# A change to a kernel

A Trainium2 kernel in raw Bass. Each change is traced through the code before it is run; then its result is given, and at the end why.

## The inputs

From the reference program:

~~~python
D_MODEL = 1024
BATCH = 1
SEQ = 1024
DEPTH = 1
GRID_W = 64
NA_HEAD_DIM = 64
NA_WIDTH = D_MODEL // 2
NA_HEADS = NA_WIDTH // NA_HEAD_DIM
NA_WIN_ROWS = 8
NA_WIN_COLS = 16
LRU_WIDTH = D_MODEL // 2
LRU_BLOCKS = 8
LRU_BLOCK_W = LRU_WIDTH // LRU_BLOCKS
LRU_C = 8.0
CONV_W = 4
FNET_WIDTH = D_MODEL // 2
FNET_GROUPS = 4
FNET_GROUP_W = FNET_WIDTH // FNET_GROUPS
N_BRANCH = 3
IN_COLS = 3 * NA_WIDTH + 2 * LRU_WIDTH + FNET_WIDTH
N_EXPERTS = 32
N_EXPERT_GROUPS = 8
EXPERTS_PER_GROUP = N_EXPERTS // N_EXPERT_GROUPS
TOP_K = 2
D_EXPERT = D_MODEL // 2
MOE_BLOCK = 128
EPS = 1e-6
kernel_name = "hybrid_na_rglru_fnet_moe_encoder"
_drawn_inputs = setup_inputs
def setup_inputs(seed: int = 0) -> dict:
    key = jax.random.key(seed)
    ks = jax.random.split(key, 32)
    L, D = DEPTH, D_MODEL
    f32 = jnp.float32
    def nrm(k, shape, fan_in, s=1.0):
        return jax.random.normal(k, shape, f32) * (s * fan_in ** -0.5)
    def small(k, shape, s=0.02):
        return jax.random.normal(k, shape, f32) * s
    u_lam = jax.random.uniform(ks[16], (L, 2, LRU_WIDTH), f32, minval=0.9, maxval=0.999)
    a_lam = u_lam ** (1.0 / LRU_C)
    lru_lambda = jnp.log(a_lam) - jnp.log1p(-a_lam)
    return {
        "x": jax.random.normal(ks[0], (BATCH, SEQ, D), f32),
        "c": jax.random.normal(ks[1], (BATCH, D), f32),
        "ada_w": nrm(ks[2], (L, D, 6 * D), D, 0.5),
        "ada_b": small(ks[3], (L, 6 * D)),
        "norm_mix_g": 1.0 + small(ks[4], (L, D), 0.05),
        "norm_ffn_g": 1.0 + small(ks[5], (L, D), 0.05),
        "w_in": nrm(ks[6], (L, D, IN_COLS), D),
        "w_branch_gate": nrm(ks[7], (L, D, N_BRANCH * D), D),
        "b_branch_gate": small(ks[8], (L, N_BRANCH * D)),
        "na_rpb": small(ks[9], (L, NA_HEADS, 2 * NA_WIN_ROWS - 1, 2 * NA_WIN_COLS - 1), 0.1),
        "lru_conv_w": nrm(ks[10], (L, CONV_W, LRU_WIDTH), CONV_W),
        "lru_conv_b": small(ks[11], (L, LRU_WIDTH)),
        "lru_w_r": nrm(ks[12], (L, 2, LRU_BLOCKS, LRU_BLOCK_W, LRU_BLOCK_W), LRU_BLOCK_W),
        "lru_b_r": small(ks[13], (L, 2, LRU_WIDTH)),
        "lru_w_i": nrm(ks[14], (L, 2, LRU_BLOCKS, LRU_BLOCK_W, LRU_BLOCK_W), LRU_BLOCK_W),
        "lru_b_i": small(ks[15], (L, 2, LRU_WIDTH)),
        "lru_lambda": lru_lambda,
        "w_proj_na": nrm(ks[17], (L, NA_WIDTH, D), NA_WIDTH),
        "w_proj_lru": nrm(ks[18], (L, LRU_WIDTH, D), LRU_WIDTH),
        "w_proj_fnet": nrm(ks[19], (L, FNET_WIDTH, D), FNET_WIDTH),
        "w_out": nrm(ks[20], (L, D, D), D),
        "w_router": nrm(ks[21], (D, N_EXPERTS), D),
        "router_bias": small(ks[22], (N_EXPERTS,), 0.01),
        "w_exp_gate": nrm(ks[23], (L, N_EXPERTS, D, D_EXPERT), D),
        "w_exp_up": nrm(ks[24], (L, N_EXPERTS, D, D_EXPERT), D),
        "w_exp_down": nrm(ks[25], (L, N_EXPERTS, D_EXPERT, D), D_EXPERT),
        "final_g": 1.0 + small(ks[26], (D,), 0.05),
    }
def setup_inputs(seed=0):
    import zlib
    import numpy as np
    out = dict(_drawn_inputs(seed))
    spreads = {}
    factors = {'b_branch_gate': 5.615, 'na_rpb': 7.632, 'lru_b_r': 29.321, 'lru_b_i': 8.0}
    for name, (base, spread) in spreads.items():
        noise = np.random.default_rng([zlib.crc32(name.encode()), seed]).standard_normal(out[name].shape)
        drawn = base * np.exp(spread * noise) if base else spread * noise
        out[name] = __import__('jax').numpy.asarray(drawn.astype(out[name].dtype))
    for name, factor in factors.items():
        out[name] = (out[name] * factor).astype(out[name].dtype)
    return out
~~~

## The kernel

This version passes the check below. Parts that the changes do not touch are left out, as marked.

~~~python
import concourse.bass as bass
from concourse import mybir
from contextlib import ExitStack
import numpy as np
D = 1024
T = 1024
P = 128
TT = T // P
KC = D // P
HALF = 512
GRID_W, ROWS = 64, 16
DH = 64
# ... lines 13 to 21 left out
CBLK = GRID_W // QC
# ... lines 23 to 25 left out
KINDS = 3
SETS = ROWS // QR * KINDS
# ... lines 28 to 30 left out
BC = BW // P
GROUPS = 4
NE, NG, EPG = 32, 8, 4
FE = 512
FC = FE // P
CAP = 32
SHIFT = 5
PAIR = 2 * CAP
NPAIR = 2048 // PAIR + NE
LIST = 2 * NPAIR + 2
RING = 10
QT = D // 4
EPS = 1e-6
NEG = -1e30
YBUF = 4
QUAD = 32
class Chain:
    def __init__(self, eng, sem):
        self.eng, self.sem, self.n, self.dyn = eng, sem, 0, None
    def mark(self, ins):
        ins.then_inc(self.sem, 1)
        self.n += 1
    def sync(self):
        self.eng.wait_ge(self.sem, self.n if self.dyn is None else self.dyn + self.n)
# ... lines 55 to 58 left out
        self.base, self.per, self.dyn = self.n, per, turn * per
# ... lines 60 to 77 left out
def build(nc, x, c, ada_w, ada_b, norm_mix_g, norm_ffn_g, w_in, w_branch_gate, b_branch_gate,
# ... lines 79 to 82 left out
    f32, f32r, i32, bf16 = mybir.dt.float32, mybir.dt.float32r, mybir.dt.int32, mybir.dt.bfloat16
    ALU, ACT, AX = mybir.AluOpType, mybir.ActivationFunctionType, mybir.AxisListType
    ADD, SUB, MUL = ALU.add, ALU.subtract, ALU.mult
    ctx = ExitStack()
    with ctx:
        ctx.enter_context(nc.allow_non_contiguous_dma("small parameter vectors are laid channel-major"))
        base = (nc.sbuf_base + 63) // 64 * 64
        def at(name, kb, shape, dt=f32):
            return nc.alloc_sbuf_tensor_at(name, shape, dt, offset=base + int(kb * 1024))
        def sem(name):
            return ctx.enter_context(nc.semaphore(name))
        xn = at("xn", 96, [P, TT, D])
        ada = [at(f"ada{i}", kb, [P, KC // 2, D]) for i, kb in enumerate((128, 144, 80))]
# ... lines 96 to 101 left out
        u_full = [at(f"u_full{i}", kb, [P, HALF]) for i, kb in enumerate((64, 66, 76, 78))]
# ... lines 103 to 126 left out
        t_a, t_b, t_c, t_d = (at(f"t_{n}", 64 + 4 * i, [P, T]) for i, n in enumerate("abcd"))
# ... lines 128 to 138 left out
        br_hi = [at(f"br_hi{i}", kb, [P, BC, T], f32r) for i, kb in enumerate((64, 112, 96))]
# ... lines 140 to 156 left out
        wr = at("wr", 202, [P, KC, NE])
        w_exp = [at(f"w_exp{r}", kb, [P, KC * FE]) for r, kb in enumerate((128, 144, 160, 80, 96, 112, 32, 48, 64, 176))]
        xg = [at(f"xg{h}", 192 + h, [P, QT]) for h in range(2)]
        xT = [at(f"xT{h}", 194 + h, [P, 2, P]) for h in range(2)]
# ... lines 161 to 167 stand in the diff
        gffn_b = at("gffn_b", 180, [P, D])
        fing = at("fing", 184, [P, D])
        res = [at(f"res{i}", 112 + 4 * i, [P, D]) for i in range(2)]
        junk2 = at("junk2", 120, [P, D])
        NM = ["score", "sel", "hit", "wgt", "rank", "slot", "ta", "tb"]
        dd = {n: at("r_" + n, 176 + i, [P, TT, NE]) for i, n in enumerate(NM)}
# ... lines 174 to 176 left out
        before = at("before", 186, [P, P])
        rbias = at("rbias", 186.5, [P, NE])
        cnt = at("cnt", 186.75, [P, 4, NE + 1])
        pairt = at("pairt", 187.5, [P, 8, TT, NG])
        slot_f = at("slot_f", 189.5, [P, 2, TT])
        slot_t = at("slot_t", 189.75, [P, 2, TT], i32)
# ... lines 183 to 188 stand in the diff
            for s in shape[1:]:
                n *= s
            t = at(name, cur[0], shape, dt)
            cur[0] += (n * 4 + 31) // 32 * 32 / 1024
            assert base + cur[0] * 1024 <= nc.sbuf_usable_end, name
            return t
        ident = small("ident", [P, P])
        cvec = small("cvec", [P, KC])
        cact = small("cact", [P, KC])
        ms = small("ms", [P, TT])
        rstd = small("rstd", [P, TT])
        mod_b = small("mod_b", [P, 2, KC])
        norm_g = small("norm_g", [P, KC])
        modv = small("modv", [P, 2, KC])
        u_scale = small("u_scale", [P, KC])
        nmax = small("nmax", [P, 2, 2])
        rsum = small("rsum", [P, 2, 2])
        rinv = small("rinv", [P, 2, 2])
        rowmask = small("rowmask", [P, 2, 2 * KR])
        conv_w = small("conv_w", [P, 4, BC])
        conv_b = small("conv_b", [P, BC])
        lru_b = small("lru_b", [P, 4, BC])
        lam = small("lam", [P, 2, BC])
        lam_t = small("lam_t", [P, 4, 2, BC])
        decay = small("decay", [P, 2, BC])
        decay2 = small("decay2", [P, 2, BC])
        ones_f = small("ones_f", [P, 1])
        bg = small("bg", [P, 3 * KC])
        ms2 = small("ms2", [P, TT])
        rstd2 = small("rstd2", [P, TT])
        tok_cur = small("tok_cur", [P, 2], i32)
        tok = small("tok", [P, TT], i32)
        quarter = small("quarter", [P, 1], i32)
        quarter_f = small("quarter_f", [P, 1])
# ... lines 223 to 235 stand in the diff
        ld_const, ld_small = sem("ld_const"), sem("ld_small")
        ld_x = [sem(f"ld_x{t}") for t in range(TT)]
        ld_ada = [sem(f"ld_ada{i}") for i in range(3)]
        ada_used = sem("ada_used")
# ... lines 240 to 256 left out
        pr_ps, gated = sem("pr_ps"), sem("gated")
        ld_wo = [sem(f"ld_wo{h}") for h in range(2)]
        wo_hi_ready, wo_ready, m_hi_ready, m_ready = (sem(n) for n in ("wo_hi_ready", "wo_ready", "m_hi_ready", "m_ready"))
        ld_gmix = sem("ld_gmix")
# ... lines 261 to 269 stand in the diff
        ld_xg, gu_ps, y_ps, st_y = ([sem(f"e_{n}{h}") for h in range(2)] for n in ("ld_xg", "gu_ps", "y_ps", "st_y"))
        xg_ps, xT_ready, silu_ready, act_ready, ht_ps, actT_ready, y_evac = (
            sem("e_" + n) for n in ("xg_ps", "xT", "silu", "act", "ht_ps", "actT", "y_evac"))
# ... lines 273 to 293 left out
        FILL = [[(kind, hp + 1) for kind in (V, K, Q)] for hp in range(PAIRS - 1)] + [[(YR, ch) for ch in range(1, BC)]]
# ... lines 295 to 298 left out
        XBANK = [4, 7, 0, 1]
        MM = 24
        HF = [slice(0, HALF), slice(HALF, T)]
        SHARE = 2 * MM * PER // UNITS
        SBANK, TBANK, YBANK = (0, 2), (3, 4), 7
# ... lines 304 to 314 left out
        def hold(eng):
            eng.sem_inc(held, 1)
        block = ctx.enter_context(nc.Block())
        @block.sync
        def _(sp):
            def load_job(k, kind, ch):
                if k >= 2:
                    sp.wait_ge(w_split, k - 1)
                cols = slice(kind * BW + ch * P, kind * BW + (ch + 1) * P)
# ... lines 324 to 345 left out
            src = bass.AP(d_rpb, 0, [[PADR * PADC, HEADS], [1, QC], [1, run]])
            sp.dma_start(skew[:].rearrange("p a b -> p (a b)")[:, 0:run], src).then_inc(ld_skew, 16)
            def store_table():
                sp.wait_ge(table_set, 1)
                for kind in range(KINDS):
                    dst = bass.AP(d_table, kind * QC * PADR * KW, [[KINDS * QC * PADR * KW, HEADS], [PADR * KW, QC], [1, PADR * KW]])
                    sp.dma_start(dst, table[:, kind].rearrange("p a b -> p (a b)")).then_inc(st_table, 16)
            def load_bias(n):
                if n >= 3:
                    sp.wait_ge(s_biased, 2 * (last_unit(n - 3) + 1))
                hp, half, kind = n // SETS, n // KINDS % 2, n % KINDS
                for side in range(2):
                    first = (((2 * hp + side) * KINDS + kind) * QC * PADR + 4 * (1 - half)) * KW
# ... lines 359 to 361 left out
            for g, w in enumerate((lru_w_r, lru_w_i)):
# ... lines 363 to 401 left out
            for b in range(3):
# ... lines 403 to 405 left out
                with sp.Fori(0, KC // 2) as two:
                    for s in range(2):
# ... lines 408 to 411 left out
                        sp.dma_start(w_raw[0][:], w_bg_v[:, :, bass.ds(dc * P + BRANCH[b], P)]).then_inc(ld_w[s], 16)
# ... lines 413 to 415 left out
                        sp.dma_start(w_pr[:], proj_v[b][:, :, bass.ds(dc * P, P)]).then_inc(ld_pr, 16)
# ... lines 417 to 427 left out
            wr_g, wr_vg = wr[:].rearrange("p c (g e) -> p c g e", e=EPG), wr_v.rearrange("p c (g e) -> p c g e", e=EPG)
            for g in range(NG):
# ... lines 430 to 433 left out
            for t in range(TT):
                if t == TT - 1:
                    sp.wait_ge(mo_ps, 2 * TT)
                    sp.dma_start(before[:], k_before).then_inc(ld_rt, 16)
                    for g in range(NG):
                        src = router_bias[EPG * group_at(g):EPG * group_at(g) + EPG].partition_broadcast(P)
                        sp.dma_start(rbias[:, EPG * g:EPG * (g + 1)], src).then_inc(ld_rt, 16)
# ... lines 441 to 443 left out
                sp.dma_start(u2_d[:, t, :], u2[:, t, :]).then_inc(st_u2, 16)
            for w in "gud":
                load_expert(1, w)
            sp.wait_ge(st_u2, 16 * TT)
# ... lines 448 to 457 stand in the diff
                sp.wait_ge(y_ps[1] if m % 3 == 2 else gu_ps[1], used[m // 3 + 1])
            for m in range(RING - 1, 3 * NE):
                if m >= RING:
# ... lines 461 to 471 left out
            sp.wait_ge(st_u2, 16 * TT)
        @block.gpsimd
        def _(pool):
            ch = Chain(pool, ch_pool)
            pool.sem_inc(pr_split, 1)
            for dst, src in [(conv_w[:, j, :], chunked(lru_conv_w[0, j])) for j in range(4)] + [
                    (conv_b[:], chunked(lru_conv_b[0])), (bg[:], chunked(b_branch_gate[0]))] + [
# ... lines 479 to 487 stand in the diff
                if wait_half is not None:
                    pool.wait_ge(job_half, wait_half)
                hold(pool)
                raw = w_raw[par] if raw is None else raw
                ch(pool.tensor_copy(w_hi[par][:], raw[:]))
                pool.tensor_tensor(w_lo[par][:], raw[:], w_hi[par][:].bitcast(f32), SUB).then_inc(w_split, 1)
# ... lines 494 to 499 left out
            for n in range(1, 2 * KC, 2):
                kc, th = n % KC, n // KC
                pool.wait_ge(u_hi_ready, n + 1)
                pool.tensor_tensor(u_lo[:, kc, HF[th]], u_full[n % 4][:], u_hi[:, kc, HF[th]].bitcast(f32), SUB).then_inc(u_lo_odd, 1)
            def build_table():
                pool.wait_ge(ld_skew, 32)
                pool.wait_ge(xt_ps, 2 * KC)
                for kind in range(KINDS):
                    c0 = QC - 8 * kind
                    mask = colmask[:, kind, :].unsqueeze(1).to_broadcast([P, PADR, KW])
                    ins = pool.tensor_tensor(table[:, kind], skew[:, :, c0:c0 + KW], mask, ADD)
                    if kind == KINDS - 1:
                        ins.then_inc(table_set, 1)
                    else:
                        ch.mark(ins)
            def mask_bias(n):
                pool.wait_ge(ld_bias[n % 3], 32 * (n // 3 + 1))
                b3 = bias[:, n % 3].rearrange("p h (r c) -> p (h r) c", c=KW)
                rows = rowmask[:, n // KINDS % 2, :].unsqueeze(2).to_broadcast([P, 2 * KR, KW])
# ... lines 519 to 524 left out
            for h in range(2):
                rows = d_y[NE * PAIR + spare * h:NE * PAIR + spare * (h + 1), :].rearrange("(p k) (a n) -> p (k a) n", p=P, n=2 * P)
                pool.dma_start(rows, zero_row[:].unsqueeze(1).to_broadcast([P, spare * D // P // (2 * P), 2 * P])).then_inc(st_y[h], 16)
# ... lines 528 to 553 left out
            for b in range(3):
                with pool.Fori(0, KC // 2) as two:
                    ch.enter(two, 4)
                    for s in range(2):
# ... lines 558 to 562 left out
                        hold(pool)
                        ch(pool.tensor_copy(w_pr_hi[s][:], w_pr[:]))
                        pool.tensor_tensor(w_pr_lo[s][:], w_pr[:], w_pr_hi[s][:].bitcast(f32), SUB).then_inc(pr_split, 1)
                    ch.leave(KC // 2)
# ... lines 567 to 578 stand in the diff
            def gather_rows(h):
                pool.indirect_dma_start(out=xg[h][:], out_offset=None, in_=u2_rows,
                                        in_offset=bass.IndirectOffsetOnAxis(ap=tok_cur[:, h:h + 1], axis=0)).then_inc(ld_xg[h], 16)
            pool.tensor_copy(tok_cur[:], tokl[:, 0:2]).then_inc(tok_ready, 1)
            pool.wait_ge(tok_ready, 1)
            for h in range(2):
                gather_rows(h)
            def next_gathers(p):
# ... lines 587 to 589 left out
                pool.tensor_copy(tok_cur[:], tokl[:, bass.ds(p * 2, 2)]).then_inc(tok_ready, 1)
                pool.wait_ge(tok_ready, p + 1)
# ... lines 592 to 595 left out
            def store_outputs(p):
                for h in range(2):
                    pool.wait_ge(y_evac, p * 2 + (h + 2))
                    hold(pool)
                    rows = d_y[bass.ds(p * PAIR + (h * CAP - PAIR), CAP), :].rearrange("t (n m) -> n t m", n=4)
# ... lines 601 to 609 left out
            for t in range(TT):
                if t >= YBUF:
                    pool.wait_ge(fin_ready_x, t - YBUF + 1)
                for k, y in enumerate((y0, y1)):
                    pool.indirect_dma_start(out=y[t % YBUF][:], out_offset=None, in_=d_y,
                                            in_offset=bass.IndirectOffsetOnAxis(ap=pair_s[:, k, t:t + 1], axis=0)).then_inc(ld_y[t % YBUF], 16)
        @block.tensor
        def _(pe):
            for s_, n_ in ((pr_ps, PR_PRIME), (acc_ps, 1), (gu_ps[1], 1), (y_ps[1], 1), (xg_ps, 1), (ht_ps, 1)):
                pe.sem_inc(s_, n_)
            def mod_vector(v):
                for h in range(2):
                    b = 2 * v + h
                    pe.wait_ge(ld_ada[b % 3], 16 * (b // 3 + 1))
                    for i in range(KC // 2):
                        kc = h * (KC // 2) + i
                        for j in range(P // QUAD):
                            last = pe.matmul(ps[QUAD * j:QUAD * (j + 1), 2 * v, 0:2 * P], crep[:, kc, :],
                                             ada[b % 3][:, i, 2 * P * j:2 * P * (j + 1)], start=(kc == 0), stop=(kc == KC - 1))
                    last.then_inc(ada_used, 1)
            pe.wait_ge(crep_ready, 1)
            def x_features(n):
# ... lines 632 to 635 left out
                for i in range(4):
                    src = xn[:, 4 * th + i, :].rearrange("p (q c) -> p c q", c=KC)[:, kc, :]
                    last = pe.transpose(ps[:, XBANK[n % 4], i * P:(i + 1) * P], src, ident[:])
                last.then_inc(xt_ps, 1)
# ... lines 640 to 662 left out
            def transpose_v(g):
                for c in range(CBLK):
                    src = vT[:, c, 4 * g:4 * g + 4, :].rearrange("p r k -> p (r k)")
                    last = pe.transpose(ps[:, 1, c * P:(c + 1) * P], src, ident[:])
                last.then_inc(vt_ps, 1)
# ... lines 668 to 677 left out
            def lru_gates(cc, d):
# ... lines 679 to 684 left out
                for g in range(2):
                    for h in range(2):
                        last = pe.matmul(ps[:, 2 * g + h, :], bd[:, (2 * g + d) * BC + cc, :], xc[:, HF[h]], start=True, stop=True)
                last.then_inc(lru_ps, 1)
            def channel_dft(g, part):
# ... lines 690 to 697 left out
                for i in range(TT // 2):
                    t = part * (TT // 2) + i
                    last = pe.matmul(ps[:, (4, 7)[i // 2], (i % 2) * 2 * P:(i % 2 + 1) * 2 * P], lx[:, 2, g, t * P:(t + 1) * P], chan[:],
                                     start=True, stop=True)
                last.then_inc(z_ps, 1)
            def position_dft(g):
# ... lines 704 to 711 left out
                for t in range(TT // 2):
                    last = pe.matmul(ps[:, 7, 0:1], z[:, 0, t, 0:P], t_nyq[:, t:t + 1], start=(t == 0), stop=(t == TT // 2 - 1))
                last.then_inc(f_ps, 1)
# ... lines 715 to 726 left out
            def scores(u):
# ... lines 728 to 731 left out
                for h in range(2):
                    own = slice(DH * h, DH * (h + 1))
                    keys = cells(kT[own, hp % 2])[:, 4 * half:4 * half + KR, COL0[c]:COL0[c] + KW]
                    pe.matmul(ps[:, SBANK[h], 0:KEYS], qT[own, hp % 2, half, c, :], keys, start=True, stop=True).then_inc(s_ps, 1)
# ... lines 736 to 749 left out
            def pair(hp):
# ... lines 751 to 756 left out
                for r in range(UNITS):
# ... lines 758 to 762 left out
                    for h in range(2):
                        pe.wait_ge(p_ready, 2 * u + h + 1)
                        for i in range(KT):
                            last = pe.transpose(ps[:, TBANK[h], i * P:(i + 1) * P], prob[:, u % 2, h, i * P:(i + 1) * P], ident[:])
                        last.then_inc(pt_ps, 1)
# ... lines 768 to 771 left out
                    cols = slice(u % 2 * P, (u % 2 + 1) * P)
                    for i in range(KT):
                        for h in range(2):
                            own = slice(DH * h, DH * (h + 1))
                            last = pe.matmul(ps[own, YBANK, cols], vtok[:, hp % 2, (half + i) * CBLK + c, own], probT[:, h, i, :],
                                             start=(i == 0), stop=(i == KT - 1))
                    last.then_inc(o_ps, 1)
# ... lines 779 to 787 left out
            for b in range(3):
                with pe.Fori(0, KC // 2) as two:
                    for s in range(2):
# ... lines 791 to 796 left out
                        for h in range(2):
                            pe.wait_ge(gated, 2 * it + (h + GATED_PRIME - 3))
                            n = 0
                            for kc in range(BC):
                                for w, x in ((w_pr_hi, br_hi[b]), (w_pr_hi, br_lo), (w_pr_lo, br_hi[b])):
                                    n += 1
                                    last = pe.matmul(ps[:, 2 * s + h, :], w[s][:, kc, :], x[:, kc, HF[h]], start=(n == 1), stop=(n == 3 * BC))
                            last.then_inc(pr_ps, 1)
# ... lines 805 to 810 left out
            for t in range(TT + 3):
                if t < TT:
                    for h in range(2):
# ... lines 814 to 819 left out
                        for kc in range(KC):
                            if t == 0 and kc % 4 == 0:
                                pe.wait_ge(wo_ready, 2 * h + kc // 4 + 1)
                            for a, b in ((m_hi, wo_hi), (m_hi, wo_lo), (m_lo, wo_hi)):
                                n += 1
                                last = pe.matmul(ps[:, q % 4, :], a[t % 2][:, kc, :], b[h][:, kc, :], start=(n == 1), stop=(n == MM))
                        last.then_inc(mo_ps, 1)
                if t >= 3:
                    pe.wait_ge(u2T_ready, t - 2)
                    if t == 3:
                        pe.wait_ge(ld_wr, 16 * NG)
                    for kc in range(KC):
                        last = pe.matmul(ps[:, 6, (t - 3) * NE:(t - 2) * NE], u2T[:, kc, :], wr[:, kc, :], start=(kc == 0), stop=(kc == KC - 1))
                    last.then_inc(ro_ps, 1)
                if 2 <= t <= TT + 1:
                    pe.wait_ge(u2_ready, t - 1)
                    v = u2[:, t - 2, :].rearrange("p (q c) -> p c q", c=KC)
                    for kc in range(KC):
                        last = pe.transpose(ps[:, 4 + kc // 4, (kc % 4) * P:(kc % 4 + 1) * P], v[:, kc, :], ident[:])
                    last.then_inc(x2t_ps, 1)
            pe.wait_ge(hit_ready, 1)
            for t in range(TT):
                for t2 in range(t + 1):
                    pe.matmul(ps[:, 7, t * NE:(t + 1) * NE], (before_b if t2 == t else ones_b)[:], hit_b[:, t2, :], start=(t2 == 0), stop=(t2 == t))
# ... lines 844 to 849 stand in the diff
                    last = pe.transpose(ps[:, h, c * P:(c + 1) * P], v[:, c, :], ident[:])
                last.then_inc(xg_ps, 1)
            def hidden_to_features(h):
                for c in range(2):
                    last = pe.transpose(ps[:, 4 + h, c * PAIR:(c + 1) * PAIR], act[h][PAIR:P, c * P:(c + 1) * P], ident[PAIR:P, PAIR:P])
                last.then_inc(ht_ps, 1)
            def gate_up(h, i):
                w = [w_exp[matrix_at(i, n)[0]] for n in "gu"]
                for kc in range(KC):
                    x = xT[h][:, kc % 2, CAP * (kc // 2):CAP * (kc // 2 + 1)]
                    for n in range(4):
                        off = kc * FE + QT * (n % 2)
                        last = pe.matmul(ps[CAP * n:CAP * (n + 1), 2 + h, 0:QT], x, w[n // 2][:, off:off + QT],
                                         start=(kc == 0), stop=(kc == KC - 1))
                last.then_inc(gu_ps[h], 1)
            def down(h, i):
                w = w_exp[matrix_at(i, "d")[0]]
                for fc in range(FC):
                    a = actT[h][:, fc % 2, CAP * (fc // 2):CAP * (fc // 2 + 1)]
                    for n in range(4):
                        off = fc * D + QT * n
                        last = pe.matmul(ps[CAP * n:CAP * (n + 1), 6 + h, 0:QT], a, w[:, off:off + QT], start=(fc == 0), stop=(fc == FC - 1))
                last.then_inc(y_ps[h], 1)
# ... lines 873 to 902 left out
        def _(sc):
            ch = Chain(sc, ch_act)
            for s_, n_ in ((silu_ready, 1), (y_evac, 3), (mrow_ready, 1), (st_mod, 16)):
                sc.sem_inc(s_, n_)
# ... lines 907 to 911 left out
            def roots(th):
                half = slice(4 * th, 4 * th + 4)
# ... lines 914 to 931 left out
            def evac(k, h, kind, ch, slot):
# ... lines 933 to 935 left out
                if kind == Q:
                    dst = qT[:, slot, h].rearrange("p c (r i) -> p r c i", i=QC)
# ... lines 938 to 949 left out
                sc.activation(dst, src, ACT.Gelu_apprx_tanh if kind == YR else ACT.Copy,
                              scale=DH ** -0.5 if kind == Q else 1.0).then_inc(job_evac, 1)
# ... lines 952 to 1032 left out
            for b in range(3):
# ... lines 1034 to 1041 left out
                with sc.Fori(0, KC // 2) as two:
                    blk = two + b * (KC // 2)
                    for s in range(2):
                        dc = two * 2 + s
                        it = dc + b * KC
                        for h in range(2):
                            if b < 2:
# ... lines 1049 to 1051 left out
                                sc.dma_start(ada_g[:], ada_v[:, kc:kc + 2, bass.ds(blk * HALF + 2 * D, HALF)]).then_inc(ld_mod, 16)
# ... lines 1053 to 1055 left out
                            sc.activation(gate[h][:], ps[:, 5 + h, :], ACT.Sigmoid,
                                          bias=bg[:, bass.ds(dc + BRANCH[b] // P, 1)]).then_inc(job_evac, 1)
                    if b < 2:
# ... lines 1059 to 1063 left out
                        sc.dma_start(d_mod.rearrange("v n -> (v n)").unsqueeze(0)[:, bass.ds(blk * HALF, HALF)], mrow[:]).then_inc(st_mod, 16)
# ... lines 1065 to 1083 left out
            sc.activation(dd["score"][:].rearrange("p a b -> p (a b)"), ps[:, 6, 0:TT * NE], ACT.Sigmoid).then_inc(score_ready, 1)
# ... lines 1085 to 1096 left out
            for t in range(TT + 1):
                if t < TT:
                    y = y0[t % YBUF]
                    sc.wait_ge(ld_y[t % YBUF], 32 * (t // YBUF + 1))
                    sc.activation(y[:], y[:], ACT.Copy, scale=pair_w[:, 0, t:t + 1]).then_inc(y_scaled, 1)
# ... lines 1102 to 1108 left out
        def _(dve):
            ch = Chain(dve, ch_dve)
            for s_, n_ in ((gated, GATED_PRIME), (ada_done, 1), (xT_ready, 1), (act_ready, 1), (actT_ready, 1)):
                dve.sem_inc(s_, n_)
            dve.wait_ge(cact_ready, 1)
            dve.tensor_copy(crep[:], cact[:].unsqueeze(2).to_broadcast([P, KC, QUAD])).then_inc(crep_ready, 1)
# ... lines 1115 to 1122 left out
            def mod_vector(v):
# ... lines 1124 to 1126 left out
                dve.tensor_tensor(v3(modtmp[:]), v3(row), diag[:].unsqueeze(2).to_broadcast([P, QUAD, KC]), MUL).then_inc(mod_read, 1)
# ... lines 1128 to 1133 left out
            for j in range(P // QUAD):
                own = slice(QUAD * j, QUAD * (j + 1))
# ... lines 1136 to 1140 left out
            for n in range(2 * KC + 1):
# ... lines 1142 to 1149 left out
                if n % 2:
# ... lines 1151 to 1153 left out
                    dve.tensor_tensor(u_lo[:, m % KC, dst], u_full[m % 4][:], u_hi[:, m % KC, dst].bitcast(f32), SUB).then_inc(u_lo_even, 1)
# ... lines 1155 to 1198 left out
            def fold_z(g):
                dve.wait_ge(z_ps, 2 * g + 2)
                half = lambda a: a.rearrange("p a b -> p (a b)")
                for i, bank in enumerate((4, 7)):
                    first, second = half(z[:, 0, 2 * i:2 * i + 2, :]), ps[:, bank, :]
                    ch(dve.tensor_tensor(half(z[:, 1, 2 * i:2 * i + 2, :]), first, second, SUB))
                    ins = dve.tensor_tensor(first, first, second, ADD)
# ... lines 1206 to 1232 left out
            def softmax(u):
# ... lines 1234 to 1241 left out
                for h in range(2):
                    dve.tensor_reduce(nmax[:, sl, h:h + 1], prob[:, sl, h, :], AX.X, ALU.max, negate=True).then_inc(s_biased, 1)
# ... lines 1244 to 1260 left out
            for b in range(3):
# ... lines 1262 to 1265 left out
                for i in range(2 * BC):
# ... lines 1267 to 1269 left out
                    ch(dve.tensor_tensor(br_lo[:, kc, HF[h]], full, br_tmp[h][:].bitcast(f32), SUB))
                    dve.tensor_copy(br_hi[b][:, kc, HF[h]], br_tmp[h][:]).then_inc(br_ready, 1)
                with dve.Fori(0, KC // 2) as two:
                    blk = two + b * (KC // 2)
                    ch.enter(two, (4, 8, 4)[b])
                    for s in range(2):
# ... lines 1276 to 1290 left out
                        for h in range(2):
                            dve.wait_ge(job_evac, 2 * (it + GATE0) + (h + 1))
                            dve.wait_ge(pr_ps, 2 * it + (h + 1 + PR_PRIME))
                            dst = merged[:, bass.ds(dc, 1), HF[h]].rearrange("p a n -> p (a n)")
# ... lines 1295 to 1304 left out
            for i in range(4):
                h, q = i // 2, i % 2
                dve.wait_ge(wo_hi_ready, i + 1)
                dve.tensor_tensor(half_of(wo_lo[h], q), half_of(wo[h], q), half_of(wo_hi[h], q).bitcast(f32), SUB).then_inc(wo_ready, 1)
# ... lines 1309 to 1311 left out
            ch.mark(dve.tensor_tensor(sh_row[:], sh_row[:], sh_b[:], ADD))
# ... lines 1313 to 1333 left out
            t3 = lambda n: dd[n][:]
            g4 = lambda a: a.rearrange("p t (g e) -> p (t g) e", e=EPG)
            dve.wait_ge(mo_ps, 2 * TT)
# ... lines 1337 to 1358 stand in the diff
            gi = gidx[:].unsqueeze(1).to_broadcast([P, TT, NG])
            ch(dve.tensor_reduce(top, gs, AX.X, ALU.max))
            tt(pairt[:, 6], gs, bc8(top), ALU.is_equal)
# ... lines 1362 to 1375 stand in the diff
            tt(t3("wgt"), t3("score"), t3("hit"), MUL)
            ch(dve.tensor_reduce(top, t3("wgt"), AX.X, ADD))
            ch(dve.reciprocal(top, top))
# ... lines 1379 to 1386 stand in the diff
            ch(dve.tensor_scalar(in_turn(cnt[:, 1, 0:NE]), cnt_i[:].rearrange("p (g e) -> p g e", e=EPG), 1.0, None, ALU.max))
            ch(dve.tensor_tensor_scan(cnt[:, 2, 1:NE + 1], cnt[:, 3, 0:NE], cnt[:, 1, 0:NE], 1.0, MUL, ADD))
            dve.tensor_copy(starts[:], cnt[0:1, 2, :]).then_inc(starts_ready, 1)
# ... lines 1390 to 1414 stand in the diff
            def row_features(h):
                dve.tensor_copy(xT[h][:].rearrange("p a b -> p (a b)"), ps[:, h, 0:2 * P]).then_inc(xT_ready, 1)
            def next_row_features(h, p):
# ... lines 1418 to 1437 left out
            for t in range(TT + 1):
                if t < TT:
                    y = y0[t % YBUF][:]
                    dve.wait_ge(y_scaled, t + 1)
                    ch(dve.scalar_tensor_tensor(y, y1[t % YBUF][:], pair_w[:, 1, t:t + 1], y, MUL, ADD))
# ... lines 1443 to 1479 left out
def kernel(**inputs):
# ... lines 1481 to 1487 left out
    for name in _INS + list(consts):
        a = _np.ascontiguousarray(consts[name] if name in consts else inputs[name])
        arrays[f"in_{name}"] = a
        args.append(nc.dram_tensor(f"in_{name}", a.shape, _mybir.dt.from_np(a.dtype), kind="ExternalInput").ap())
    args.append(nc.dram_tensor("out_0", (1, T, D), _mybir.dt.float32, kind="ExternalOutput").ap())
# ... lines 1493 to 1495 left out
~~~

## The check

Each version is built for the chip and then run in the instruction-level simulator with its race detector on. The run must end, and the outputs must be finite and agree with the reference within bounds. A version can fail by a data race, a semaphore race, a deadlock, NaN or inf, wrong values, a read of memory that it has not written, or a refusal by the build. The simulator fills memory that was never written with NaN and refuses most reads of bytes that still belong to an earlier tile.

## Change 1, to the kernel above

~~~diff
--- before.py
+++ after.py
@@ -161,7 +161,11 @@
         act = [at(f"act{h}", 196 + h, [P, QT]) for h in range(2)]
         actT = [at(f"actT{h}", 198 + 0.5 * h, [P, 2, PAIR]) for h in range(2)]
         yb = [at(f"yb{h}", 199 + h, [P, QT]) for h in range(2)]
-        tokl = at("tokl", 201, [P, LIST], i32)
+        lane_hit = at("lane_hit", 192, [P, 2 * TT, CAP])
+        turn_hit = at("turn_hit", 194, [P, 2 * TT, LIST])
+        tokl = at("tokl", 203, [P, LIST], i32)
+        count_i = at("count_i", 203.625, [P, LIST], i32)
+        count_f = at("count_f", 204.25, [P, LIST])
         y0 = [at(f"y0_{i}", 64 + 4 * i, [P, D]) for i in range(YBUF)]
         y1 = [at(f"y1_{i}", 80 + 4 * i, [P, D]) for i in range(YBUF)]
         gffn = at("gffn", 176, [P, D])
@@ -183,6 +187,11 @@
         slot_u = at("slot_u", 190, [P, 2, TT], i32)
         gidx = at("gidx", 190.25, [P, NG])
         cnt_i = at("cnt_i", 190.5, [P, NE], i32)
+        lane = at("lane", 190.75, [P, 2 * TT])
+        turn = at("turn", 190.875, [P, 2 * TT])
+        tok4 = at("tok4", 191, [P, TT])
+        first_rank = at("first_rank", 191.125, [P, EPG])
+        couples = at("couples", 180, [P, TT * NG, 6])
         cur = [205.0]
         def small(name, shape, dt=f32):
             n = 1
@@ -223,13 +232,11 @@
         pair_w = small("pair_w", [P, 2, TT])
         pair_s = small("pair_s", [P, 2, TT], i32)
         starts = small("starts", [1, NE + 1], i32)
-        zero_i = small("zero_i", [CAP, LIST], i32)
         ps = ctx.enter_context(nc.psum_tensor("ps", [P, 8, HALF], f32))
         d_rpb = nc.dram_tensor("d_rpb", (HEADS, PADR * PADC), f32, kind="Internal")
         d_table = nc.dram_tensor("d_table", (HEADS, KINDS, QC, PADR, KW), f32, kind="Internal")
         d_mod = nc.dram_tensor("d_mod", (4, D), f32, kind="Internal").ap()
         d_u2 = nc.dram_tensor("d_u2", (T, D), f32, kind="Internal").ap()
-        d_list = nc.dram_tensor("d_list", (CAP * LIST, 1), i32, kind="Internal").ap()
         d_y = nc.dram_tensor("d_y", (NPAIR * PAIR, D), f32, kind="Internal").ap()
         held = sem("held")
         ch_dve, ch_act, ch_pool = sem("ch_dve"), sem("ch_act"), sem("ch_pool")
@@ -261,9 +268,9 @@
         ld_rows, ld_wr = sem("ld_rows"), sem("ld_wr")
         mo_ps, x1_half, ms2_ready, root2, u2_ready, x2t_ps, u2T_ready, ro_ps = (sem(n) for n in (
             "mo_ps", "x1_half", "ms2_ready", "root2", "u2_ready", "x2t_ps", "u2T_ready", "ro_ps"))
-        st_u2, st_zero = sem("st_u2"), sem("st_zero")
-        ld_rt, score_ready, hit_ready, rank_ps, slots_ready, starts_ready, st_list, ld_list, tok_ready = (sem(n) for n in (
-            "ld_rt", "score_ready", "hit_ready", "rank_ps", "slots_ready", "starts_ready", "st_list", "ld_list", "tok_ready"))
+        st_u2 = sem("st_u2")
+        ld_rt, score_ready, hit_ready, rank_ps, count_ready, slots_ready, late_hits, early_hits, list_ps, starts_ready, tok_ready = (sem(n) for n in (
+            "ld_rt", "score_ready", "hit_ready", "rank_ps", "count_ready", "slots_ready", "late_hits", "early_hits", "list_ps", "starts_ready", "tok_ready"))
         zero_set = sem("zero_set")
         ld_wt = [sem(f"e_ld{r}") for r in range(RING)]
         quarter_ready, tok_ready4 = sem("e_quarter"), sem("e_tok4")
@@ -448,10 +455,7 @@
             sp.wait_ge(x2t_ps, TT)
             for w in "gud":
                 load_expert(2, w)
-            sp.wait_ge(st_list, 16 * 2 * TT)
-            for q in range(4):
-                sp.dma_start(tokl[CAP * q:CAP * (q + 1), :], d_list.rearrange("(p l) o -> p (l o)", p=CAP)).then_inc(ld_list, 16)
-            sp.wait_ge(slots_ready, 1)
+            sp.wait_ge(slots_ready, 2)
             sp.wait_ge(starts_ready, 1)
             used = [None] + [sp.value_load(starts[0:1, i + 1:i + 2], min_val=i + 2, max_val=NPAIR + 1) for i in range(NE)]
             def wait_used(m):
@@ -479,9 +483,7 @@
                     (lru_b[:, 2 * g + d, :], chunked(v[0, d])) for g, v in enumerate((lru_b_r, lru_b_i)) for d in range(2)] + [
                     (lam[:, d, :], chunked(lru_lambda[0, d])) for d in range(2)]:
                 pool.dma_start(dst, src).then_inc(ld_small, 16)
-            ch.mark(pool.memset(zero_i[:], 0))
             ch(pool.iota(tok[:], [[P, TT]], base=0, channel_multiplier=1))
-            pool.dma_start(d_list.rearrange("(p l) o -> p (l o)", p=CAP), zero_i[:]).then_inc(st_zero, 16)
             pool.iota(quarter[:], [[0, 1]], base=0, channel_multiplier=1).then_inc(quarter_ready, 1)
             def split(k, par, need, wait_half, raw=None):
                 pool.wait_ge(ld_w[par], need)
@@ -567,12 +569,8 @@
             for t in range(TT):
                 pool.wait_ge(m_hi_ready, t + 1)
                 pool.tensor_tensor(m_lo[t % 2][:], merged[:, :, t * P:(t + 1) * P], m_hi[t % 2][:].bitcast(f32), SUB).then_inc(m_ready, 1)
-            pool.wait_ge(slots_ready, 1)
-            pool.wait_ge(st_zero, 16)
-            for k in range(2):
-                for t in range(TT):
-                    pool.indirect_dma_start(out=d_list, out_offset=bass.IndirectOffsetOnAxis(ap=slot_t[:, k, t:t + 1], axis=0),
-                                            in_=tok[:, t:t + 1], in_offset=None).then_inc(st_list, 16)
+            ch(pool.iota(count_i[:], [[1, LIST]], base=0, channel_multiplier=0))
+            pool.tensor_copy(count_f[:], count_i[:]).then_inc(count_ready, 1)
             end = pool.value_load(starts[0:1, NE:NE + 1], min_val=NE + 1, max_val=NPAIR + 1)
             pool.wait_ge(st_u2, 16 * TT)
             pool.wait_ge(tok_ready4, 1)
@@ -844,6 +842,14 @@
             for t in range(TT):
                 last = pe.matmul(ps[:, 7, TT * NE:(TT + 1) * NE], ones_b[:], hit_b[:, t, :], start=(t == 0), stop=(t == TT - 1))
             last.then_inc(rank_ps, 1)
+            pe.wait_ge(early_hits, 1)
+            for i in range(2 * TT):
+                if i == TT:
+                    pe.wait_ge(late_hits, 1)
+                for q in range(P // CAP):
+                    last = pe.matmul(ps[CAP * q:CAP * (q + 1), 2, 0:LIST], lane_hit[:, i, :], turn_hit[:, i, :],
+                                     start=(i == 0), stop=(i == 2 * TT - 1))
+            last.then_inc(list_ps, 1)
             def rows_to_features(h):
                 v = xg[h][:].rearrange("p (m c) -> p c m", c=2)
                 for c in range(2):
@@ -1337,22 +1343,30 @@
             ch.mark(dve.memset(ones_b[:], 1.0))
             for g in range(NG):
                 ch.mark(dve.memset(gidx[:, g:g + 1], float(group_at(g) - NG)))
+            ch.mark(dve.memset(cnt[:, 3, :], 1.0))
+            ch.mark(dve.memset(cnt[:, 2, :], 1.0))
+            for e in range(EPG):
+                ch.mark(dve.memset(first_rank[:, e:e + 1], float(EPG - 1 - e)))
+            dve.wait_ge(quarter_ready, 1)
+            ch(dve.tensor_single_scalar(quarter[:], quarter[:], SHIFT, ALU.arith_shift_right))
+            ch(dve.tensor_copy(quarter_f[:], quarter[:]))
+            ch(dve.tensor_copy(tok4[:], tok[:]))
+            ch(dve.tensor_scalar(tok4[:], tok4[:], 4.0, None, MUL))
+            dve.wait_ge(count_ready, 1)
             dve.wait_ge(ld_rt, 16 * (NG + 1))
             ch(dve.tensor_copy(before_b[:], before[:]))
             dve.wait_ge(score_ready, 1)
             ch(dve.tensor_tensor(t3("sel"), t3("score"), rbias[:].unsqueeze(1).to_broadcast([P, TT, NE]), ADD))
             pt = [pairt[:, i].rearrange("p t g -> p (t g)") for i in range(8)]
-            se = [g4(t3("sel"))[:, :, e] for e in range(EPG)]
+            se = g4(t3("sel"))
             tt = lambda o, a, b, op: ch(dve.tensor_tensor(o, a, b, op))
-            tt(pt[0], se[0], se[1], ALU.max)
-            tt(pt[1], se[0], se[1], ALU.min)
-            tt(pt[2], se[2], se[3], ALU.max)
-            tt(pt[3], se[2], se[3], ALU.min)
-            tt(pt[4], pt[0], pt[2], ALU.max)
-            tt(pt[5], pt[0], pt[2], ALU.min)
-            tt(pt[1], pt[1], pt[3], ALU.max)
-            tt(pt[5], pt[5], pt[1], ALU.max)
-            tt(pt[4], pt[4], pt[5], ADD)
+            def each_couple(op):
+                for a, at0 in ((0, 0), (1, 3), (2, 5)):
+                    n = EPG - 1 - a
+                    ch.mark(dve.tensor_tensor(couples[:, :, at0:at0 + n], se[:, :, a:a + 1].to_broadcast([P, TT * NG, n]), se[:, :, a + 1:], op))
+                ch.sync()
+            each_couple(ADD)
+            ch(dve.tensor_reduce(pt[4], couples[:], AX.X, ALU.max))
             gs = pairt[:, 4]
             top = slot_f[:, 0, :]
             bc8 = lambda a: a.unsqueeze(2).to_broadcast([P, TT, NG])
@@ -1362,14 +1376,17 @@
             tt(pairt[:, 6], pairt[:, 6], gi, MUL)
             ch(dve.tensor_reduce(top, pairt[:, 6], AX.X, ALU.min))
             tt(pairt[:, 7], gi, bc8(top), ALU.is_equal)
-            rk = g4(t3("ta"))
-            for e in range(EPG):
-                ch(dve.memset(rk[:, :, e], float(EPG - 1 - e)))
-            for a in range(EPG):
-                for b in range(a + 1, EPG):
-                    tt(pt[0], se[a], se[b], ALU.is_ge)
-                    tt(rk[:, :, b], rk[:, :, b], pt[0], ADD)
-                    tt(rk[:, :, a], rk[:, :, a], pt[0], SUB)
+            rk = g4(t3("tb"))
+            each_couple(ALU.is_ge)
+            start_at = lambda a: first_rank[:, a:].unsqueeze(1).to_broadcast([P, TT * NG, EPG - a])
+            ch.mark(dve.tensor_reduce(pt[0], couples[:, :, 0:3], AX.X, ADD))
+            ch.mark(dve.tensor_tensor(pt[1], couples[:, :, 3], couples[:, :, 4], ADD))
+            ch(dve.tensor_tensor(rk[:, :, 1:], couples[:, :, 0:3], start_at(1), ADD))
+            ch.mark(dve.tensor_scalar(rk[:, :, 0], pt[0], -1.0, float(EPG - 1), MUL, ADD))
+            ch(dve.tensor_tensor(rk[:, :, 2:], rk[:, :, 2:], couples[:, :, 3:5], ADD))
+            ch.mark(dve.tensor_tensor(rk[:, :, 1], rk[:, :, 1], pt[1], SUB))
+            ch.mark(dve.tensor_tensor(rk[:, :, 3], rk[:, :, 3], couples[:, :, 5], ADD))
+            ch(dve.tensor_tensor(rk[:, :, 2], rk[:, :, 2], couples[:, :, 5], SUB))
             ch(dve.scalar_tensor_tensor(g4(t3("hit")), rk, 1.5, pt[7].unsqueeze(2).to_broadcast([P, TT * NG, EPG]), ALU.is_lt, MUL))
             dve.tensor_copy(hit_b[:], t3("hit")).then_inc(hit_ready, 1)
             bc32 = lambda a: a.unsqueeze(2).to_broadcast([P, TT, NE])
@@ -1379,8 +1396,6 @@
             tt(t3("wgt"), t3("wgt"), bc32(top), MUL)
             dve.wait_ge(rank_ps, 1)
             ch(dve.tensor_copy(cnt[:, 0, 0:NE], ps[:, 7, TT * NE:(TT + 1) * NE]))
-            ch.mark(dve.memset(cnt[:, 3, :], 1.0))
-            ch.mark(dve.memset(cnt[:, 2, :], 1.0))
             in_turn = lambda a: a.rearrange("p (e g) -> p g e", e=EPG)
             ch(dve.tensor_scalar(cnt_i[:], cnt[:, 0, 0:NE], float(PAIR - 1), None, ADD))
             ch(dve.tensor_single_scalar(cnt_i[:], cnt_i[:], SHIFT + 1, ALU.arith_shift_right))
@@ -1390,25 +1405,35 @@
             ch(dve.tensor_scalar(cnt[:, 3, 0:NE].rearrange("p (g e) -> p g e", e=EPG), in_turn(cnt[:, 2, 0:NE]), float(PAIR), float(1 - PAIR), MUL, ADD))
             tt(t3("slot"), ps[:, 7, 0:TT * NE].rearrange("p (t e) -> p t e", e=NE), cnt[:, 3, 0:NE].unsqueeze(1).to_broadcast([P, TT, NE]), ADD)
             tt(t3("slot"), t3("slot"), t3("hit"), MUL)
+            flat_slot = slot_f[:].rearrange("p k t -> p (k t)")
+            ch.mark(dve.tensor_reduce(slot_f[:, 0, :], t3("slot"), AX.X, ALU.max))
+            ch(dve.tensor_reduce(slot_f[:, 1, :], t3("slot"), AX.X, ADD))
+            ch(dve.tensor_tensor(slot_f[:, 1, :], slot_f[:, 1, :], slot_f[:, 0, :], SUB))
+            ch(dve.tensor_scalar(pair_s[:], slot_f[:], 1.0, None, SUB))
+            ch.mark(dve.tensor_single_scalar(slot_u[:], pair_s[:], CAP - 1, ALU.bitwise_and))
+            ch(dve.tensor_single_scalar(slot_t[:], pair_s[:], SHIFT, ALU.arith_shift_right))
+            dve.tensor_copy(turn[:], slot_t[:].rearrange("p k t -> p (k t)")).then_inc(slots_ready, 1)
+            dve.wait_ge(slots_ready, 1)
+            ch(dve.tensor_copy(lane[:], slot_u[:].rearrange("p k t -> p (k t)")))
+            lanes = count_f[:, 0:CAP].unsqueeze(1).to_broadcast([P, 2 * TT, CAP])
+            ch(dve.tensor_tensor(lane_hit[:], lanes, lane[:].unsqueeze(2).to_broadcast([P, 2 * TT, CAP]), ALU.is_equal))
             for k in range(2):
-                top = slot_f[:, k, :]
-                ch(dve.tensor_reduce(top, t3("slot"), AX.X, ALU.max))
-                tt(t3("ta"), t3("slot"), bc32(top), ALU.is_equal)
-                tt(t3("tb"), t3("ta"), t3("wgt"), MUL)
-                ch(dve.tensor_reduce(pair_w[:, k, :], t3("tb"), AX.X, ADD))
-                if k == 0:
-                    tt(t3("ta"), t3("ta"), t3("slot"), MUL)
-                    tt(t3("slot"), t3("slot"), t3("ta"), SUB)
-            ch(dve.tensor_scalar(slot_f[:], slot_f[:], 1.0, None, SUB))
-            ch(dve.tensor_copy(pair_s[:], slot_f[:]))
-            ch(dve.tensor_single_scalar(slot_u[:], pair_s[:], CAP - 1, ALU.bitwise_and))
-            ch(dve.tensor_single_scalar(slot_t[:], pair_s[:], SHIFT, ALU.arith_shift_right))
-            dve.scalar_tensor_tensor(slot_t[:], slot_u[:], float(LIST), slot_t[:], MUL, ADD).then_inc(slots_ready, 1)
-            dve.wait_ge(quarter_ready, 1)
-            ch(dve.tensor_single_scalar(quarter[:], quarter[:], SHIFT, ALU.arith_shift_right))
-            ch(dve.tensor_copy(quarter_f[:], quarter[:]))
-            dve.wait_ge(ld_list, 16 * 4)
-            dve.tensor_scalar(tokl[:], tokl[:], 4.0, quarter_f[:], MUL, ADD).then_inc(tok_ready4, 1)
+                own = lane_hit[:, TT * k:TT * (k + 1), :]
+                ch.mark(dve.tensor_tensor(own, own, tok4[:].unsqueeze(2).to_broadcast([P, TT, CAP]), MUL))
+            steps = count_f[:].unsqueeze(1).to_broadcast([P, TT, LIST])
+            for k, ready in enumerate((early_hits, late_hits)):
+                own = slice(TT * k, TT * (k + 1))
+                dve.tensor_tensor(turn_hit[:, own, :], steps, turn[:, own].unsqueeze(2).to_broadcast([P, TT, LIST]), ALU.is_equal).then_inc(ready, 1)
+            own_slot = [t3("ta"), t3("tb")]
+            for k in range(2):
+                ch.mark(dve.tensor_tensor(own_slot[k], t3("slot"), bc32(slot_f[:, k, :]), ALU.is_equal))
+            ch.sync()
+            dve.wait_ge(list_ps, 1)
+            dve.tensor_scalar(tokl[:], ps[:, 2, 0:LIST], quarter_f[:], None, ADD).then_inc(tok_ready4, 1)
+            for k in range(2):
+                ch(dve.tensor_tensor(own_slot[k], own_slot[k], t3("wgt"), MUL))
+                ch(dve.tensor_reduce(pair_w[:, k, :], own_slot[k], AX.X, ADD))
+            dve.sem_inc(slots_ready, 1)
             def hidden_features(h, p):
                 dve.wait_ge(ht_ps, p * 2 + h)
                 dve.tensor_copy(actT[h][:].rearrange("p a b -> p (a b)"), ps[:, 4 + h, 0:4 * CAP]).then_inc(actT_ready, 1)
~~~

### Trace

1. The hunks in order.
   - Layout: `lane_hit` at 192, `turn_hit` at 194, `tokl` moved from 201 to 203, `count_i` at 203.625, `count_f` at 204.25.
   - Layout: `lane`, `turn`, `tok4`, `first_rank` at 190.75 to 191.125, `couples` at 180.
   - `zero_i` and the DRAM tensor `d_list` go.
   - Semaphores: `st_zero`, `st_list`, `ld_list` go; `count_ready`, `late_hits`, `early_hits`, `list_ps` come.
   - Sync queue: the reload of `tokl` goes, and the wait on `slots_ready` becomes 2.
   - Pool, start: the zero memset and its store go.
   - Pool, middle: the waits on `slots_ready` and `st_zero` and the 16 scatters go; an iota and a copy to `count_f` come.
   - Tensor queue: 64 matmuls into bank 2, columns 0 to 129.
   - Vector queue: constants moved up, expert ranking over couples, one-hot operands, `tokl` read from PSUM, weights last, then `sem_inc(slots_ready, 1)`.

2. Sizes. NPAIR = 2048/64 + 32 = 64 and LIST = 130. `lane_hit` is 16·32·4 = 2048 bytes, so 192 to 194. `turn_hit` is 16·130·4 = 8320 bytes, so 194 to 202.125. `tokl` is 520 bytes, 203 to 203.508; `count_i` ends at 204.133 and `count_f` at 204.758, below `cur = [205.0]`. Who owned 203 to 205 earlier stands in lines left out.

3. Does `turn_hit` overrun `wr`, which starts at 202? It does by 128 bytes. The last read of `wr` is the router matmul for token tile 7, marked by `ro_ps`. The vector queue passes `dve.wait_ge(score_ready, 1)` long before writing `turn_hit`, and the score activation reads the complete logits in bank 6. The wait in front of that activation is in lines left out, but the logits it consumes come from those matmuls. The overlap is sequential.

4. Do the one-hots collide with `xg`, `xT`, `act`, `actT`, `yb` (192 to 201)? The first gathers into `xg` come after `pool.wait_ge(tok_ready4, 1)`. That increment sits on the `tokl` write, which follows `dve.wait_ge(list_ps, 1)`, fired by the last list matmul. The remaining buffers are filled downstream of those gathers.

5. `couples` is 64·6·4 = 1536 bytes, 180 to 181.5, over `rank` and the first half of `slot`. `slot` is first written after `rank_ps`, which follows `hit_ready`, after the last read of `couples`. The `rk` in `tb` is consumed by the `hit` line before `own_slot` reuses `tb`.

6. Ranking. Couples are (0,1),(0,2),(0,3) in columns 0 to 2, (1,2),(1,3) in 3 and 4, (2,3) in 5. Expert 0 gets 3 − sum(c0..c2). Expert 1 gets 2 + c0 − c3 − c4. Expert 2 gets 1 + c1 + c3 − c5. Expert 3 gets 0 + c2 + c4 + c5. The old loop gave the same counts. The group score, the maximum couple sum, equals the sum of the two largest. Values agree.

7. Slots. `slot_f[:, 1]` is sum minus max of two nonzero entries, so the smaller slot. `pair_s` subtracts 1; `lane` is the low five bits and `turn` is the value shifted by 5. The list matmul sums 4·token where lane and turn match, into each 32-partition block. Adding `quarter_f` = partition >> 5 gives 4·token + q, as before; unused places give q.

8. Bank 2. Each `q` writes its own quadrant, with `start=(i == 0)`. The Trainium skill's PSUM page says a first matmul clears bits over the bank in the quadrants it writes, so four open groups in four quadrants are independent. The vector read follows `list_ps`, which is on the last matmul, and matmuls complete in program order. Both operands are SBUF fp32, 32 stationary columns and 130 moving columns.

9. Is `w_exp[9]` (176 to 192) loaded over live routing data? The sync queue waits `slots_ready` ≥ 2. The second increment follows chained `pair_w` reductions, so readers of `wgt`, `ta`, `tb` are finished. `lane`, `turn` and `tok4` were consumed before `list_ps`.

10. `tok4` reads `tok`. The tok iota is issued through `ch(...)`, and the later quarter iota increments `quarter_ready`, which the vector queue awaits. `count_f` is covered by `dve.wait_ge(count_ready, 1)`.

11. Which reads relied on the removed `pool.wait_ge(slots_ready, 1)`? The hunk is contiguous; the new pool order is:
   - `pool.tensor_copy(count_f[:], count_i[:]).then_inc(count_ready, 1)`
   - `end = pool.value_load(starts[0:1, NE:NE + 1], min_val=NE + 1, max_val=NPAIR + 1)`
   - `pool.wait_ge(st_u2, 16 * TT)`
   - `pool.wait_ge(tok_ready4, 1)`

   The writer is `dve.tensor_copy(starts[:], cnt[0:1, 2, :]).then_inc(starts_ready, 1)`. Before the change the vector queue put `starts` ahead of the instruction that incremented `slots_ready`, and the pool waited on that before loading.

12. Does anything else order that load after the write? The pool's preceding waits are `m_hi_ready` up to 8, in the `m_lo` loop. The vector write needs `hit_ready`, then `rank_ps`, and now also `count_ready`, which this very pool stream produces before the load. No pool wait on `starts_ready` stands between, and `tok_ready4` is awaited one line too late. The sync queue shows the needed form: it waits `starts_ready` before its own `value_load`.

13. Is the write ordered after the load instead? `count_ready` is on the copy before the load, so it says nothing about the load. Neither direction is ordered. In time the pool arrives once the eighth `m_lo` tile is done, while projection, router, scores and ranks still lie ahead, so the load takes bytes of `starts` that the visible code has not yet written, and `end` holds rubbish.

14. Vector neighbours of the hand-over: `lane_hit` is multiplied in place under `ch.mark` with no sync, and `early_hits` sits on a later vector instruction. The Trainium skill gives that queue as strict FIFO; the increment on the later op comes behind both multiplies. This is minor beside step 12.

15. Weighing. The list built by matmul, the aliases and the new ranking hold. The fault is the pool's load of `starts[0, NE]`, unordered with the vector write on every schedule. The same early load also reads unwritten bytes, so a range or unwritten-memory refusal is the second candidate. The race needs no particular value and is what the detector is for: the forecast is a data race on `starts`.

Verdict before the run: it fails with a data race (chance of passing: 4 in 100).

### Result

The version read memory that it had not written, or went out of bounds.

~~~text
RuntimeError: Attempt to read data for sbuf tensor starts_229 (id: 186) accessed memory that's uninitialized
~~~

## Trying a fix

Steps 11 to 13 found this fault. The message names `starts_229` (id: 186), the tensor `starts`, as uninitialized when read: the pool's load of `starts[0:1, NE:NE + 1]` lost its cover with `pool.wait_ge(slots_ready, 1)`. The pool has to wait for `starts_ready`, after `count_ready` is posted.

~~~diff
--- before.py
+++ after.py
@@ -572,4 +572,5 @@
             ch(pool.iota(count_i[:], [[1, LIST]], base=0, channel_multiplier=0))
             pool.tensor_copy(count_f[:], count_i[:]).then_inc(count_ready, 1)
+            pool.wait_ge(starts_ready, 1)
             end = pool.value_load(starts[0:1, NE:NE + 1], min_val=NE + 1, max_val=NPAIR + 1)
             pool.wait_ge(st_u2, 16 * TT)
~~~

`starts_ready` is posted by the copy that writes all of `starts`, so the load follows the write. The wait closes no cycle: the vector queue needs only `count_ready` from this stretch, posted just before. `pair_s` is complete before `tok_ready4`, and `pair_w` before the first row features. What remains is a second fault behind the first: the bytes from 203 to 205, whose earlier owner is not printed, or the unsynced multiplies before `early_hits`. Chance of passing: 82 in 100.

The patched version passed the check.

The pass confirms the pool's load as the faulting reader, which the message does not name: the patch adds only one wait in front of it. It cures the fault; no chip ran it. Nothing usable is given up, since a load before the write has no valid value. The bytes from 203 to 205 and the multiplies before `early_hits` drew no report, but no run tested those hunks alone. The load could also have been moved below `pool.wait_ge(tok_ready4, 1)`: no printed line between uses `end`, and the vector queue posts `tok_ready4` behind the write of `starts`. That was not run.

## Why change 1 failed

The rule comes from the code and from the Trainium skill's big-picture page: engines run in parallel and synchronize only through semaphores. Before the change the load was covered indirectly, because `slots_ready` was incremented behind the write on the vector queue; `starts_ready` sits on the write itself. A chip would be harmed too: `end` would hold stale bytes (not run).

The trace in hindsight. Steps 11 to 13 found the cause; step 15 chose the wrong report. It ranked the race first and the unwritten read "second candidate", without asking which check the early load meets first. Step 13 already had it: the load "takes bytes of `starts` that the visible code has not yet written". The vector queue's `dve.wait_ge(count_ready, 1)` stands before the score work, so the read comes far ahead of the only printed write, and the check lists a read of memory that the version has not written among its failures.

Step 13's "Neither direction is ordered" is true of the semaphores, but the vector queue cannot begin its score work until `count_ready` is posted, just before the load, and the write of `starts` lies well behind that work, which makes the early read all but certain. Step 12's "one line too late" is a miscount: the wait on `tok_ready4` stands two lines after the load.

Step 14 holds: the increment on the later vector instruction comes behind both multiplies, and the patched version keeps those lines and passes.

To carry over. When a wait is removed along with the block it served, check every later read on that queue for a producer the wait covered indirectly. If the first write lies well behind the unguarded read, expect a report of unwritten memory before a report of a race.
